# A change to a kernel

A Trainium2 kernel in Tile. Each change is traced through the code before it is run; then its result is given, and at the end why.

## The inputs

From the reference program:

~~~python
D_MODEL = 2048
BATCH = 1
SEQ = 256
DEPTH = 2
N_MIXERS = 2
N_ATTN_LAYERS = (DEPTH + N_MIXERS - 1) // N_MIXERS
N_RNN_LAYERS = DEPTH // N_MIXERS
GRID_W = 64
ROPE_THETA = 10000.0
HEAD_DIM = 128
N_Q_HEADS = D_MODEL // HEAD_DIM
N_KV_HEADS = 4
GQA_GROUP = N_Q_HEADS // N_KV_HEADS
Q_BLOCK = 128
ROPE_AXIS_DIM = HEAD_DIM // 2
ROPE_FREQS = ROPE_AXIS_DIM // 2
QKV_DIM = (N_Q_HEADS + 2 * N_KV_HEADS) * HEAD_DIM
D_RNN = D_MODEL
RNN_BLOCK_W = 256
RNN_BLOCKS = D_RNN // RNN_BLOCK_W
CONV_W = 4
CONV_LEFT = 2
CONV_RIGHT = CONV_W - 1 - CONV_LEFT
LRU_C = 8.0
D_FF = -(-8 * D_MODEL // (3 * 256)) * 256
EPS = 1e-6
kernel_name = "hybrid_axial_gqa_rglru_encoder"
_drawn_inputs = setup_inputs
def setup_inputs(seed: int = 0) -> dict:
    key = jax.random.key(seed)
    ks = jax.random.split(key, 24)
    f32 = jnp.float32
    def nrm(k, shape, fan_in):
        return jax.random.normal(k, shape, f32) * (fan_in ** -0.5)
    def small(k, shape, scale=0.01):
        return jax.random.normal(k, shape, f32) * scale
    u = jax.random.uniform(ks[15], (N_RNN_LAYERS, 2, D_RNN), f32, minval=0.9, maxval=0.999)
    s_lam = u ** (1.0 / LRU_C)
    rnn_lambda = jnp.log(s_lam) - jnp.log1p(-s_lam)
    return {
        "x": jax.random.normal(ks[0], (BATCH, SEQ, D_MODEL), f32),
        "norm_mix": 1.0 + small(ks[1], (DEPTH, D_MODEL), 0.02),
        "norm_ffn": 1.0 + small(ks[2], (DEPTH, D_MODEL), 0.02),
        "attn_w_qkv": nrm(ks[3], (N_ATTN_LAYERS, D_MODEL, QKV_DIM), D_MODEL),
        "attn_q_gain": 1.0 + small(ks[4], (N_ATTN_LAYERS, HEAD_DIM), 0.02),
        "attn_k_gain": 1.0 + small(ks[5], (N_ATTN_LAYERS, HEAD_DIM), 0.02),
        "attn_w_o": nrm(ks[6], (N_ATTN_LAYERS, N_Q_HEADS * HEAD_DIM, D_MODEL), N_Q_HEADS * HEAD_DIM),
        "rnn_w_in": nrm(ks[7], (N_RNN_LAYERS, D_MODEL, 2 * D_RNN), D_MODEL),
        "rnn_conv_w": nrm(ks[8], (N_RNN_LAYERS, CONV_W, D_RNN), CONV_W),
        "rnn_conv_b": small(ks[9], (N_RNN_LAYERS, D_RNN)),
        "rnn_w_a": nrm(ks[10], (N_RNN_LAYERS, 2, RNN_BLOCKS, RNN_BLOCK_W, RNN_BLOCK_W), RNN_BLOCK_W),
        "rnn_b_a": small(ks[11], (N_RNN_LAYERS, 2, D_RNN)),
        "rnn_w_i": nrm(ks[12], (N_RNN_LAYERS, 2, RNN_BLOCKS, RNN_BLOCK_W, RNN_BLOCK_W), RNN_BLOCK_W),
        "rnn_b_i": small(ks[13], (N_RNN_LAYERS, 2, D_RNN)),
        "rnn_lambda": rnn_lambda,
        "rnn_w_out": nrm(ks[14], (N_RNN_LAYERS, D_RNN, D_MODEL), D_RNN),
        "ffn_w_gate": nrm(ks[16], (DEPTH, D_MODEL, D_FF), D_MODEL),
        "ffn_w_up": nrm(ks[17], (DEPTH, D_MODEL, D_FF), D_MODEL),
        "ffn_w_down": nrm(ks[18], (DEPTH, D_FF, D_MODEL), D_FF),
    }
def setup_inputs(seed=0):
    import zlib
    import numpy as np
    out = dict(_drawn_inputs(seed))
    spreads = {}
    factors = {'norm_mix': 3.765,
     'norm_ffn': 2.669,
     'attn_q_gain': 8.0,
     'attn_k_gain': 8.0,
     'rnn_b_a': 44.938,
     'rnn_b_i': 32.626,
     'rnn_conv_b': 3.228}
    for name, (base, spread) in spreads.items():
        noise = np.random.default_rng([zlib.crc32(name.encode()), seed]).standard_normal(out[name].shape)
        drawn = base * np.exp(spread * noise) if base else spread * noise
        out[name] = __import__('jax').numpy.asarray(drawn.astype(out[name].dtype))
    for name, factor in factors.items():
        out[name] = (out[name] * factor).astype(out[name].dtype)
    return out
~~~

## The kernel

This version passes the check below.

~~~python
from contextlib import ExitStack
from functools import partial
import numpy as np
import concourse.bacc as bacc
import concourse.bass as bass
import concourse.tile as tile
from concourse import mybir
from concourse._compat import with_exitstack
from concourse.bass_utils import run_bass_kernel_spmd
F32 = mybir.dt.float32
F32R = mybir.dt.float32r
AF = mybir.ActivationFunctionType
ALU = mybir.AluOpType
AX = mybir.AxisListType
P = 128
S = 256
D = 2048
KT = D // P
NQ = 16
NKV = 4
GROUP = NQ // NKV
NBLK = 8
DFF = 5632
PARTS = [8, 8, 8, 8, 12]
UNIT = 4
SEVEN = (0, 1, 2, 4, 5, 6)
FEWER = {0: (0, 5, 6), 1: (4, 5, 6), 2: (1, 4, 5, 6)}
HALF = 8
CHUNK = HALF * P
WIDE = 512
RING = 5
MORE = 2
RAWS = 3
SCRATCH = 8192
NW = D // WIDE
COMMON = {"ssq", "nm", "nr", "rsq_s"}
EPS = 1e-6
LRU_C = 8.0
GRID_W = 64
WARM = 10
FIRST = 41
ONES = 2
NORM = 9
SPREAD = 26
ROTATE = (6, 10, 14, 18)
KEYS = (46, 49, 52, 55)
USUAL = (17, 22, 18, 9, 9)
EARLY = (32, 31, 30, 28, 26, 24)
LATE = ((10, 23, 15, 13, 9), (5, 18, 17, 9, 5))
GATE_BUFS = 4
FRONT = 5
WHEN = (18, 25, 32, 39, 42, 46, 50, 54, 58, 60, 62, 64, 66, 70, 74)
WHEN_FIRST = (37, 40, 44, 48, 51, 54, 58, 61, 63, 65, 67, 69, 71, 75, 79)
WHEN_LAST = (5, 9, 13, 17, 19, 20, 21, 24, 24, 25, 26, 27, 33, 39, 39)
PK = {}
_o = 0
for _n, _w in (
    ("norm_mix", 32), ("gains", 2), ("norm_ffn", 32), ("conv_w", 64), ("conv_b", 16),
    ("b_a", 32), ("b_i", 32), ("lam", 32),
):
    PK[_n] = _o
    _o += _w
PKW = _o
PK0 = 34
AXES = [64 * a + 32 * h + f for h in range(2) for a in range(2) for f in range(32)]
@with_exitstack
def trunk(ctx, tc, w, out):
    nc = tc.nc
    act, dve, pool, pe, sync = nc.scalar, nc.vector, nc.gpsimd, nc.tensor, nc.sync
    cst = ctx.enter_context(tc.tile_pool(name="cst", bufs=1))
    wp = ctx.enter_context(tc.tile_pool(name="wp", bufs=3))
    xp = ctx.enter_context(tc.tile_pool(name="xp", bufs=16))
    tp = ctx.enter_context(tc.tile_pool(name="tp", bufs=2))
    scope = [tp]
    ps_a = ctx.enter_context(tc.tile_pool(name="ps_a", bufs=4, space=bass.MemoryType.PSUM))
    ps_m = ctx.enter_context(tc.tile_pool(name="ps_m", bufs=4, space=bass.MemoryType.PSUM))
    uid = [0]
    def nm(s):
        uid[0] += 1
        return f"{s}_{uid[0]}"
    def tmp(tag, shape=(P, S), dt=F32, bufs=2):
        pl = tp if tag in COMMON else scope[-1]
        return pl.tile(list(shape), dt, tag=tag, name=nm(tag), bufs=bufs)
    newest = {}
    def follow(i, j):
        tc.add_manual_dep(
            i.ins, j.ins.name,
            mybir.DependencyInfo(mybir.DependencyClass.NoSync, mybir.DependencyReason.DATA),
            reason="order",
        )
    ring, held, ft, ahead, tail, parted = [0], [], [], [], [], []
    def parts(shape):
        n = ring[0] = (ring[0] + 1) % (RING + MORE)
        if ft and n >= RING:
            return [scope[-1].tile(shape, F32R, tag="x" + t, name=nm(t), bufs=MORE) for t in ("hi", "lo")]
        return [wp.tile(shape, F32R, tag=t, name=nm(t), bufs=RING) for t in ("hi", "lo")]
    used = [0]
    def landing(shape):
        n = used[0] = (used[0] + 1) % (RING + RAWS)
        if ft and n >= RING:
            return scope[-1].tile(shape, F32, tag="xraw", name=nm("raw"), bufs=RAWS)
        return wp.tile(shape, F32, tag="raw", name=nm("raw"), bufs=RING)
    def behind(key, i):
        if key in newest:
            follow(i, newest[key])
        newest[key] = i
        for rule in [rule for rule in ahead if key == rule[2]]:
            rule[0] -= 1
            if rule[0] == 0:
                follow(i, rule[1])
                ahead.remove(rule)
    def load_half(src, pieces=1, then=None, transfers=1):
        raw = landing([P, CHUNK])
        hi, lo = parts([P, CHUNK])
        n = src.shape[1]
        for i in range(0, n, n // transfers):
            to = raw.rearrange("p (a b) -> p a b", a=n)[:, i : i + n // transfers, :]
            newest["load"] = sync.dma_start(out=to, in_=src[:, i : i + n // transfers, :])
        for i in range(pieces):
            sl = slice(i * CHUNK // pieces, (i + 1) * CHUNK // pieces)
            if i == pieces - 1 and then:
                then()
            behind("cast", act.copy(hi[:, sl], raw[:, sl]))
            behind("rest", dve.tensor_tensor(lo[:, sl], raw[:, sl], hi[:, sl].bitcast(F32), ALU.subtract))
        for rule in held:
            rule[0] -= 1
            if rule[0] < 0:
                follow(newest[rule[1]], rule[2])
        return hi, lo
    def load_seven(srcs, soon):
        raw = [landing([P, 2, WIDE]) for _ in range(2)]
        for r, src in zip(raw, srcs):
            sync.dma_start(out=r, in_=src)
        (b11, b21), (t1, b22) = ([r[:, j, :] for j in range(2)] for r in raw)
        got = {}
        def two(src, names):
            hi, lo = parts([P, 2, WIDE])
            behind("cast", act.copy(hi, src))
            behind("rest", dve.tensor_tensor(lo, src, hi[:].bitcast(F32), ALU.subtract))
            for j, name in enumerate(names):
                got[name] = hi[:, j, :], lo[:, j, :]
        def combine(o, x, y, op, hi, lo):
            behind("rest", dve.tensor_tensor(o, x, y, op))
            behind("cast", act.copy(hi, o))
            return lambda: behind("rest", dve.tensor_tensor(lo, o, hi.bitcast(F32), ALU.subtract))
        if soon:
            behind("rest", dve.tensor_tensor(t1, b11, t1, ALU.add))
        else:
            pool.dma_start(out=t1, in_=b11, accum_op=ALU.add)
        two(raw[0], ("b11", "b21"))
        two(raw[1], ("t1", "b22"))
        if tail:
            tail.pop(0)()
        one = [tmp(t, (P, WIDE), F32R) for t in ("ohi", "olo")]
        hi, lo = parts([P, 2, WIDE])
        got["t2"] = tuple(one)
        got["t3"], got["t4"] = ((hi[:, j, :], lo[:, j, :]) for j in range(2))
        t2 = b22
        rests = [
            combine(t2, t1, b22, ALU.add, *got["t2"]),
            combine(b11, t2, b11, ALU.subtract, *got["t3"]),
            combine(b21, t2, b21, ALU.add, *got["t4"]),
        ]
        while parted:
            follow(parted.pop(), newest["cast"])
        for rest in rests:
            rest()
        return got
    def halves(src):
        return [src[:, a : a + HALF, :] for a in range(0, KT, HALF)]
    def pairs(src):
        return [src[c] for c in range(src.shape[0])]
    def out_order(src, late=1):
        groups = [pairs(src[g]) for g in range(NW)]
        return sum([g[:-late] for g in groups[:2]] + [g[-late:] for g in groups[:2]] + groups[2:], [])
    def ffn_plan():
        at = np.cumsum([0] + PARTS) // UNIT
        plan = [("unit", i) for i in range(at[1])]
        for p in range(len(PARTS) - 1):
            for n, i in enumerate(range(at[p + 1], at[p + 2])):
                plan.append(("unit", i))
                plan += [("down", (p, g)) for g in range(2 * n, min(2 * n + 2, NW))]
        return plan
    def ffn_order(l):
        seq = []
        for what, i in ffn_plan():
            if what == "down":
                seq += pairs(w[f"w_down{l}_{i[0]}"][i[1]])
                continue
            both = [(w[f"w_gate{l}"][i, c], w[f"w_up{l}"][i, c]) for c in range(KT // 2)]
            seq += sum(([b] if c in (FEWER.get(i, SEVEN)) else list(b) for c, b in enumerate(both)), [])
        return seq + out_order(w[f"w_down{l}_{len(PARTS) - 1}"], UNIT // 2)
    order = [w["w_k"][i] for i in range(2 * KT // 4)]
    order += pairs(w["w_v"][0]) + sum((halves(w["w_q"][h]) for h in range(NQ)), [])
    order += out_order(w["w_o"]) + ffn_order(0)
    for b in range(-1, NBLK):
        xin = range(2 * b + 2, 2 * b + 4) if b + 1 < NBLK else []
        yin = range(KT + 2 * b, KT + 2 * b + 2) if b >= 0 else []
        both = [halves(w["w_in"][c]) for c in (*xin, *yin)]
        order += sum(zip(*both), ()) if b < 0 else sum(both, [])
    order += out_order(w["w_out"]) + ffn_order(1)
    taken, stock = [0], []
    def half():
        return stock.pop(0) if stock else bring()
    def bring():
        n = taken[0]
        taken[0] += 1
        if n == 0:
            return load_half(order[n], 2, first_x, 2)
        if n < KT // 2 and n % 2 == 0:
            load_x(2 * n, 4)
        if n == KT // 2 - 2:
            load_tables()
        got = load_seven(order[n], all(isinstance(o, bass.AP) for o in order[n - 3 : n])) if isinstance(order[n], tuple) else load_half(order[n], 2 if n == 1 else 1)
        g = n - KT // 2 - 1
        if 0 <= g < NW:
            sl = slice(g * WIDE, (g + 1) * WIDE)
            follow(sync.dma_start(out=x_tm[:, :, sl], in_=w["xt"][:, :, sl]), newest["load"])
        g -= 1
        if 0 < g <= NW:
            follow(newest["cast"], newest["square"])
        if 0 <= g < NW:
            token_squares(g)
        return got
    def narrow():
        hi, lo = half()
        return [(hi[:, i * P : (i + 1) * P], lo[:, i * P : (i + 1) * P]) for i in range(HALF)]
    clock = [0]
    waiting = []
    def later(delay, fn):
        waiting.append((clock[0] + delay, fn))
    def step():
        clock[0] += 1
        due = [i for i, (t, _) in enumerate(waiting) if t <= clock[0]]
        if due:
            waiting.pop(due[0])[1]()
    def flush():
        while waiting:
            waiting.pop(0)[1]()
    def new_acc():
        return ps_a.tile([P, 2 * S], F32, tag="acc", name=nm("acc"))
    TURNED = ((0, 0), (0, 1), (1, 1), (1, 0))
    def blocks(acc, wt, xs, k0, total=KT):
        for i in range(0, len(wt), 2):
            last = k0 + i + 2 == total
            for n, (j, part) in enumerate(TURNED):
                k, w, stop = k0 + i + j, wt[i + j][part], last and n == 3
                if part:
                    pe.matmul(acc[:, S:], w, xs[k][:, :S], start=False, stop=stop)
                else:
                    pe.matmul(acc, w, xs[k], start=(k == 0), stop=stop)
                if n % 2:
                    step()
    def project(xs):
        acc = new_acc()
        for k0 in range(0, len(xs), HALF):
            blocks(acc, narrow(), xs, k0, len(xs))
        return acc
    def three(o, hi, lo, x, start, stop):
        pe.matmul(o, hi, x[:, :S], start=start, stop=False)
        pe.matmul(o, hi, x[:, S:], start=False, stop=False)
        pe.matmul(o, lo, x[:, :S], start=False, stop=stop)
    def project_both(xs):
        banks = [new_acc() for _ in range(2)]
        for k0 in range(0, KT, HALF):
            wts = [narrow() for _ in banks]
            for i in range(0, HALF, HALF // 2):
                for bank, wt in zip(banks, wts):
                    blocks(bank, wt[i : i + HALF // 2], xs, k0 + i)
        return banks
    def block(xs, k, a):
        return tuple(xs[k][:, s + a * P : s + (a + 1) * P] for s in (0, S))
    def product(o, x, wt, start, stop):
        (xh, xl), (wh, wl) = x, wt
        pe.matmul(o, xh, wh, start=start, stop=False)
        pe.matmul(o, xl, wh, start=False, stop=False)
        step()
        pe.matmul(o, xh, wl, start=False, stop=stop)
        step()
    def wide(accs, xs, k0, total, fresh=None):
        hi, lo = half()
        fresh = fresh or (k0 == 0, k0 == 0)
        for n in range(4):
            j, a = (n % 2, n // 2) if k0 + 2 == total else (n // 2, n % 2)
            part = [t[:, j * WIDE : (j + 1) * WIDE] for t in (hi, lo)]
            product(accs[a], block(xs, k0 + j, a), part, j == 0 and fresh[a], k0 + j == total - 1)
    def wide_project(xs, total, bank=new_acc):
        accs = [bank() for _ in range(2)]
        for k0 in range(0, total, 2):
            wide(accs, xs, k0, total)
        return accs
    def add_residual(g, accs, norm, store=False, scale=None):
        for a in range(2):
            o = x_tm[:, a, g * WIDE : (g + 1) * WIDE]
            if scale is None:
                dve.tensor_tensor(o, o, accs[a], ALU.add)
            else:
                dve.scalar_tensor_tensor(o, accs[a], scale[:, a : a + 1], o, ALU.mult, ALU.add)
            if store:
                sync.dma_start(out=out[:, a, g * WIDE : (g + 1) * WIDE], in_=o)
        if norm is not None:
            norm.add(g)
    def groups(xs, total, ready, between, done):
        front = [[new_acc() for _ in range(2)] for _ in range(2)]
        for accs in front:
            for k0 in range(0, ready, 2):
                wide(accs, xs, k0, total)
        between()
        for g in range(NW):
            for k0 in range(ready, total, 2) if g < 2 else ():
                wide(front[g], xs, k0, total)
            done(g, front[g] if g < 2 else wide_project(xs, total))
    def output(xs, norm, close):
        def between():
            flush()
            close()
        groups(xs, KT, KT - 2, between, partial(add_residual, norm=norm))
    def evac(acc, tag):
        t = tmp(tag, bufs=4)
        act.copy(t, acc[:, S:])
        dve.tensor_tensor(t, acc[:, :S], t, ALU.add)
        return t
    def split(dst, src, eng=dve):
        (eng.copy if eng is act else eng.tensor_copy)(dst[:, :S], src)
        newest["split"] = dve.tensor_tensor(dst[:, S:], src, dst[:, :S].bitcast(F32), ALU.subtract)
    x_tm = cst.tile([P, 2, D], F32, tag="x", name="x")
    ident = cst.tile([P, P], F32, tag="ident", name="ident")
    pk = cst.tile([P, PKW], F32, tag="pk", name="pk")
    at = ctx.enter_context(ExitStack())
    ap = at.enter_context(tc.tile_pool(name="ap", bufs=2))
    scope.append(ap)
    xq = [ap.tile([P, 4, S], F32, tag=f"xq{k}", name=f"xq{k}", bufs=1) for k in range(KT // 4)]
    cn = ap.tile([P, 2 * S], F32, tag="cn", name="cn", bufs=1)
    ones = cst.tile([P, P], F32, tag="ones", name="ones")
    act.dma_start(out=pk[:, :PK0], in_=w["pk"][:, :PK0])
    pool.memset(ones, 1.0)
    idle = ps_m.tile([P, P], F32, tag="pm", name=nm("pm"))
    for i in range(WARM):
        pe.matmul(idle, ones, ones, start=True, stop=True)
    rope_c, rope_s = cn[:, :S], cn[:, S:]
    def col(name, i):
        o = PK[name] + i
        return pk[:, o : o + 1]
    def turn_blocks(src, engines, own=None, spread=None):
        turned = tmp("one", (P, 2, WIDE), bufs=1)
        own = tmp("two", (P, 2, WIDE), bufs=1) if own is None else own
        dve.transpose(turned, src)
        t = own.rearrange("p a (b c) -> p (a b) c", c=S)
        def move(i):
            of = turned[32 * i : 32 * i + 32].rearrange("p a (k j c) -> p k a j c", k=4, j=4)
            for j in range(4):
                to = t[32 * j : 32 * j + 32].rearrange("p k (a i c) -> p k a i c", a=2, i=4)
                eng = engines[(4 * i + j) % len(engines)]
                m = (eng.copy if eng is act else eng.tensor_copy)(to[:, :, :, i, :], of[:, :, :, j, :])
                if spread is not None:
                    behind("cast", m)
        for i in range(4):
            move(i) if spread is None else spread.append(partial(move, i))
        return t
    class Norm:
        def __init__(self, gname, gofs):
            self.g = (gname, gofs)
            self.xs = []
            self.ss = tmp("ssq", (P, 2, NW))
            self.forms = {}
        def scale(self, src):
            k = len(self.xs)
            g = col(self.g[0], self.g[1] + k)
            t = xp.tile([P, 2 * S], F32R, tag="xg", name=nm("xg"), bufs=16)
            newest["xh"] = act.activation(t[:, :S], src, AF.Copy, scale=g)
            newest["xl"] = dve.scalar_tensor_tensor(
                t[:, S:], src, g, t[:, :S].bitcast(F32), ALU.mult, ALU.subtract
            )
            self.xs.append(t)
        def square(self, g, a):
            sq = tmp("nsq" if not ft else "form", (P, WIDE), bufs=1 if not ft else 2)
            o = x_tm[:, a, g * WIDE : (g + 1) * WIDE]
            return act.activation(sq, o, AF.Square, accum_out=self.ss[:, a, g : g + 1])
        def add(self, g):
            for a in range(2):
                self.square(g, a)
            if g == NW - 1:
                self.finish()
            self.turn(g, (act, pool) if g < NW - 1 else (dve, act, dve, pool))
            if g == NW - 1 and self.g[0] == "norm_mix":
                held.extend([[4, "cast", newest["xh"]], [4, "rest", newest["xl"]]])
        def turn(self, g, engines):
            t = turn_blocks(x_tm[:, :, g * WIDE : (g + 1) * WIDE], engines)
            for k in range(4):
                self.scale(t[:, k, :])
            for i in range(2):
                if self.g[0] == "norm_ffn" and 2 * g + i in SEVEN:
                    self.form(2 * g + i, t[:, 2 * i : 2 * i + 2, :])
        def form(self, c, src):
            v, t = (tmp("form", (P, 2 * S)).rearrange("p (a b) -> p a b", a=n) for n in (2, 4))
            for j in range(2):
                act.activation(v[:, j, :], src[:, j, :], AF.Copy, scale=col(self.g[0], self.g[1] + 2 * c + j))
            (a11, a21), (a12, a22) = ([v[:, j, a * P : (a + 1) * P] for a in range(2)] for j in range(2))
            for i, x, y, op in (
                (0, a21, a22, ALU.subtract), (1, a11, a21, ALU.subtract),
                (2, t[:, 0, :], a11, ALU.subtract), (3, a12, t[:, 2, :], ALU.add),
            ):
                pool.tensor_tensor(t[:, i, :], x, y, op)
            hi, lo = (tmp(f"f{n}", (P, 4, P), F32R, bufs=len(SEVEN)) for n in "hl")
            act.copy(hi, t)
            dve.tensor_tensor(lo, t, hi[:].bitcast(F32), ALU.subtract)
            self.forms[c] = [(hi[:, i, :], lo[:, i, :]) for i in range(4)]
        def mean(self):
            ms = tmp("nm", (P, 2))
            dve.tensor_reduce(ms, self.ss, AX.X, ALU.add)
            return ms
        def finish(self):
            ms = self.mean()
            dve.tensor_scalar(ms, ms, 1.0 / D, EPS, ALU.mult, ALU.add)
            self.r = rsqrt(ms, "nr")
        def spread(self):
            dg, pst = tmp("dg", bufs=1), ps_m.tile([P, 2 * S], F32, tag="pm", name=nm("pm"))
            for a in range(2):
                sl = slice(a * P, a * P + P)
                dve.tensor_scalar(dg[:, sl], ident, self.r[:, a : a + 1], None, ALU.mult)
                pe.matmul(pst[:, sl], ones, dg[:, sl], start=True, stop=True)
            self.row = tmp("row", bufs=1)
            act.copy(self.row, pst[:, :S])
    def rsqrt(v, tag):
        shape = v.shape
        r = tmp(tag, shape)
        t = tmp("rsq_t" if shape[1] == S else "rsq_s", shape)
        table_act(t, v, AF.Ln)
        table_act(r, t, AF.Exp, scale=-0.5)
        dve.tensor_tensor(t, v, r, ALU.mult)
        dve.scalar_tensor_tensor(t, t, -0.5, r, ALU.mult, ALU.mult)
        dve.scalar_tensor_tensor(r, t, 1.5, r, ALU.add, ALU.mult)
        return r
    prev = [None]
    def table_op(i):
        if prev[0] is not None:
            follow(i, prev[0])
        prev[0] = i
    def table_act(*a, **k):
        table_op(act.activation(*a, **k))
    def ln_exp_tables():
        table_op(act.preload_act_table_set("natural_log_exp_and_others"))
    sync.dma_start(out=xq[0][:, :2, :], in_=w["x"][:, :2, :])
    ln_exp_tables()
    n0 = Norm("norm_mix", 0)
    def load_x(k0, n):
        a = k0 % 4
        sync.dma_start(out=xq[k0 // 4][:, a : a + n, :], in_=w["x"][:, k0 : k0 + n, :])
        for k in range(k0, k0 + n):
            n0.scale(xq[k // 4][:, k % 4, :])
    def first_x():
        for k in range(2):
            n0.scale(xq[0][:, k, :])
        follow(newest["xh"], newest["cast"])
        load_x(2, 2)
    eb = ap.tile([P, S], F32, tag="eb", name="eb", bufs=1)
    ebt = ap.tile([P, 2], F32, tag="ebt", name="ebt", bufs=1)
    gq = ap.tile([P, 1], F32, tag="gq", name="gq", bufs=1)
    rope = []
    r_t = []
    def token_squares(g):
        for a in range(2):
            newest["square"] = n0.square(g, a)
            follow(newest["square"], newest["cast"])
    def load_tables():
        sync.dma_start(out=cn, in_=w["cn"][:, : 2 * S])
        sync.dma_start(out=ident, in_=w["cn"][:, 2 * S :])
        dve.tensor_scalar(gq, col("gains", 0), float(P) ** -0.5, None, ALU.mult)
        tabs = [ap.tile([P, S], F32, tag=f"rope{k}", name=f"rope{k}", bufs=1) for k in range(2)]
        for t, src in zip(tabs, (rope_c, rope_s)):
            act.activation(t, src, AF.Copy, scale=gq)
        for src in (rope_c, rope_s):
            act.activation(src, src, AF.Copy, scale=col("gains", 1))
        rope.extend([tabs, (rope_c, rope_s)])
    def first_rms():
        ms = n0.mean()
        dve.tensor_scalar(ebt, ms, EPS / D, EPS * EPS, ALU.mult, ALU.add)
        dg = eb
        for a in range(2):
            dve.tensor_scalar(dg[:, a * P : (a + 1) * P], ident, ebt[:, a : a + 1], None, ALU.mult)
        dve.tensor_scalar(ms, ms, 1.0 / D, EPS, ALU.mult, ALU.add)
        r_t.append(rsqrt(ms, "rt0"))
        keys_values()
        def over_tokens():
            pst = ps_m.tile([P, 2 * S], F32, tag="pm", name=nm("pm"))
            for a in range(2):
                sl = slice(a * P, a * P + P)
                pe.matmul(pst[:, sl], ones, dg[:, sl], start=True, stop=True)
            act.copy(eb, pst[:, :S])
        later(ONES, over_tokens)
    k_acc = [new_acc() for _ in range(NKV)]
    for i in range(2 * KT // 4):
        wt = narrow()
        for k in (0, 2):
            for j in range(2):
                blocks(k_acc[2 * (i % 2) + j], wt[4 * j + k : 4 * j + k + 2], n0.xs, 4 * (i // 2) + k)
    later(FIRST, first_rms)
    def rope_sum(y, tabs, dst, eng=pool):
        c, s = tabs
        b = tmp("hb")
        for i in range(2):
            j = 1 - i
            eng.tensor_tensor(b[64 * j : 64 * j + 64], y[64 * i : 64 * i + 64], s[64 * i : 64 * i + 64], ALU.mult)
        eng.tensor_tensor(dst, y, c, ALU.mult)
        eng.tensor_tensor(dst, dst, b, ALU.add)
    def key(h, acc):
        y = evac(acc, "hy")
        sq = tmp("hsq" if h < 2 else "hq")
        pair = tmp("pr", (P, 2, S)) if h % 2 == 0 else None
        kf.extend([pair[:, i, :] for i in range(2)] if pair is not None else [])
        def rotate():
            act.activation(sq, y, AF.Square)
            rope_sum(y, rope[1], kf[h], dve)
        def stage():
            pst = ps_m.tile([P, 2 * S], F32, tag="pm", name=nm("pm"))
            pe.matmul(pst[:, :S], ones, sq, start=True, stop=True)
            v = tmp("fg")
            dve.scalar_tensor_tensor(v, pst[:, :S], 1.0 / P, eb, ALU.mult, ALU.add)
            dve.tensor_tensor(kf[h], kf[h], rsqrt(v, "fu"), ALU.mult)
            split(kT[h], kf[h])
        later(ROTATE[h], rotate)
        later(KEYS[h], stage)
    kf = []
    kT, vt, v_all = [], [], []
    def keys_values():
        kv = [ap.tile([P, 2, 2 * S], F32R, tag=f"xq{k}", name=f"kv{k}", bufs=1) for k in range(KT // 4)]
        kT.extend(kv[h // 2][:, h % 2, :] for h in range(NKV))
        v_all.extend(t.rearrange("p h (a b d) -> p a b h d", a=2, b=2) for t in kv[2:])
        vt.extend(v_all[h // 2][:, :, :, h % 2, :] for h in range(NKV))
    for h in range(NKV):
        key(h, k_acc[h])
    for a, acc in enumerate(wide_project(n0.xs, KT)):
        r = r_t[0][:, a : a + 1]
        for src, v in zip(acc.rearrange("p (t h d) -> t p h d", t=2, h=2), v_all):
            act.activation(v[:, 0, a], src, AF.Copy, scale=r)
            dve.scalar_tensor_tensor(v[:, 1, a], src, r, v[:, 0, a].bitcast(F32), ALU.mult, ALU.subtract)
    sync.dma_start(out=pk[:, PK0:], in_=w["pk"][:, PK0:])
    def attend(h, acc, dst):
        late = h >= NQ - 1
        eng = dve if late else pool
        d_sum, d_sc, d_turn, d_val, d_split = LATE[h - NQ] if h >= NQ - 2 else USUAL
        if h < len(EARLY):
            d_sc = EARLY[h]
        g = h // GROUP
        y = evac(acc, "hy")
        q = tmp("hq")
        rope_sum(y, rope[0], q, eng)
        qs = tmp("qs", (P, 2 * S), F32R)
        ms = tmp("ms", (P, 2))
        factor = []
        def sums():
            yt = ps_m.tile([P, 2, P], F32, tag="pm", name=nm("pm"))
            for a in range(2):
                pe.transpose(yt[:, a, :], y[:, a * P : (a + 1) * P], ident)
            for a in range(2):
                act.activation(yt[:, a, :], yt[:, a, :], AF.Square, accum_out=ms[:, a : a + 1])
            v = tmp("hv2", (P, 2))
            dve.scalar_tensor_tensor(v, ms, 1.0 / P, ebt, ALU.mult, ALU.add)
            factor.append(rsqrt(v, "hf2"))
        def scores():
            sc = ps_m.tile([P, 2, S], F32, tag="pm", name=nm("pm"))
            for a in range(2):
                three(sc[:, a, :], qs[:, a * P : (a + 1) * P], qs[:, S + a * P : S + (a + 1) * P], kT[g], True, True)
            f = factor.pop()
            mx = tmp("mx", (P, 2))
            dve.tensor_reduce(mx, sc, AX.X, ALU.max, negate=True)
            ahead.append([4, dve.tensor_tensor(mx, mx, f, ALU.mult), "rest"])
            pr = tmp("pr", (P, 2, S))
            sm = tmp("sm", (P, 2))
            for a in range(2):
                o = slice(a, a + 1)
                table_act(pr[:, a, :], sc[:, a, :], AF.Exp, bias=mx[:, o], scale=f[:, o], accum_out=sm[:, o])
            rs = tmp("rs", (P, 2))
            ahead.append([5, dve.reciprocal(rs, sm), "rest"])
            for a in range(2):
                divided = act.activation(pr[:, a, :], pr[:, a, :], AF.Copy, scale=rs[:, a : a + 1])
            ahead.append([5, divided, "cast"])
            def turn():
                pt = ps_m.tile([P, 2, S], F32, tag="pm", name=nm("pm"))
                for b in range(2):
                    for a in range(2):
                        pe.transpose(pt[:, b, a * P : (a + 1) * P], pr[:, a, b * P : (b + 1) * P], ident)
                pT = tmp("pT", (P, 2, 2 * S), F32R)
                ahead.append([4, act.copy(pT[:, :, :S], pt), "cast"])
                rest = dve.tensor_tensor(pT[:, :, S:], pt, pT[:, :, :S].bitcast(F32), ALU.subtract)
                ahead.append([4, rest, "rest"])
                def values():
                    po = ps_m.tile([P, 2 * S], F32, tag="pm", name=nm("pm"))
                    for b in range(2):
                        three(po[:, :S], vt[g][:, 0, b, :], vt[g][:, 1, b, :], pT[:, b, :], b == 0, b == 1)
                    split(dst, po[:, :S], act)
                later(d_val, values)
            later(d_turn, turn)
        later(d_split, partial(split, qs, q))
        later(d_sum, sums)
        later(d_sc, scores)
    def act_four():
        return xp.tile([P, UNIT, 2 * S], F32R, tag="act", name=nm("act"), bufs=4)
    def act_tiles(n):
        return [t[:, i, :] for t in [act_four() for _ in range(n // UNIT)] for i in range(UNIT)]
    o_t = act_tiles(NQ)
    for h in range(NQ):
        attend(h, project(n0.xs), o_t[h])
    cs = cst.tile([P, 32], F32, tag="cs", name="cs")
    ncs = cst.tile([P, 32], F32, tag="ncs", name="ncs")
    def decay_constants():
        lam = pk[:, PK["lam"] : PK["lam"] + 32]
        e, s, s2, q = (tmp(f"lr{i}", (P, 32), bufs=1) for i in range(4))
        dve.tensor_scalar(s, lam, -1.0, None, ALU.mult)
        dve.tensor_tensor(e, lam, s, ALU.max)
        table_act(e, e, AF.Exp, scale=-1.0)
        dve.tensor_scalar(s2, e, 2.0, None, ALU.add)
        dve.reciprocal(s2, s2)
        dve.tensor_tensor(e, e, s2, ALU.mult)
        dve.tensor_tensor(s2, e, e, ALU.mult)
        dve.tensor_scalar(q, s2, 2.0 / 15.0, 2.0 / 13.0, ALU.mult, ALU.add)
        for d in (11, 9, 7, 5, 3, 1):
            dve.tensor_tensor(q, q, s2, ALU.mult)
            dve.tensor_scalar(q, q, 2.0 / d, None, ALU.add)
        dve.tensor_tensor(q, q, e, ALU.mult)
        dve.scalar_tensor_tensor(q, s, 0.0, q, ALU.max, ALU.add)
        dve.tensor_scalar(cs, q, LRU_C, None, ALU.mult)
        dve.tensor_scalar(ncs, q, -LRU_C, None, ALU.mult)
    def begin_ffn():
        scope.pop()
        ft.append(ExitStack())
        scope.append(ft[0].enter_context(tc.tile_pool(name="fp", bufs=2)))
    def end_attention():
        decay_constants()
        at.close()
        begin_ffn()
    nf = Norm("norm_ffn", 0)
    output(o_t, nf, end_attention)
    def ffn(norm, nxt):
        def bank():
            return ps_m.tile([P, 2 * S], F32, tag="pm", name=nm("pm"))
        def unit(seven, beside, engines, soon, early):
            xs, r = norm.xs, [norm.r[:, a : a + 1] for a in range(2)]
            m1, p5, p6, p7 = (bank() for _ in range(4))
            c11, c21, c12, c22 = (new_acc() for _ in range(4))
            new = [m1, p5, p7, p6, c11, c21, c12, c22]
            def fresh(o):
                n = len(new)
                new[:] = [b for b in new if b is not o]
                return len(new) < n
            one, h = (tmp(n, (P, 2, WIDE), bufs=1) for n in ("one", "two"))
            (base, u), (v, x) = ([t[:, a, :] for a in range(2)] for t in (one, h))
            def sums():
                follow(act.copy(base, m1), newest["cast"])
                first = dve.tensor_tensor(u, base, p6, ALU.add)
                if early:
                    follow(first, newest["rest"])
                dve.tensor_tensor(v, u, p5, ALU.subtract)
                dve.tensor_tensor(u, u, p7, ALU.add)
                ahead.append([2, dve.tensor_tensor(x, u, p5, ALU.subtract), "rest"])
            for c in range(KT // 2):
                if c not in seven:
                    for pair in ((c11, c21), (c12, c22)):
                        wide(pair, xs, 2 * c, KT, [fresh(o) for o in pair])
                        if tail and pair[0] is c11 and (c > seven[-1] or tail[0] in wholes):
                            tail.pop(0)()
                        if pair[0] is c11 and c == seven[-1] + 1:
                            stock.extend([bring() for _ in range(3 if early else 0)])
                            sums()
                    continue
                wt, end = half(), c == seven[-1]
                n1, n3, n2, n4 = norm.forms[c]
                a11, a12, a22 = block(xs, 2 * c, 0), block(xs, 2 * c + 1, 0), block(xs, 2 * c + 1, 1)
                for o, y, b in (
                    (m1, a11, "b11"), (c11, a12, "b21"), (p5, n1, "t1"), (c12, n4, "b22"),
                    (p6, n2, "t2"), (p7, n3, "t3"), (c21, a22, "t4"),
                ):
                    product(o, y, wt[b], fresh(o), end and any(o is m for m in (m1, p5, p7, p6)))
            for o, y, b in ((base, base, c11), (u, u, c21)):
                features = dve.tensor_tensor(o, y, b, ALU.add)
            for a, (o, y, b) in enumerate(((base, v, c12), (u, x, c22))):
                table_act(o, o, AF.Silu, scale=r[a])
                last = dve.tensor_tensor(y, b, y, ALU.subtract)
            dve.tensor_tensor(h, h, one, ALU.mult)
            ahead.extend([[1 if soon else 3, features, "rest"], [2 if soon else 4, last, "rest"]])
            t, ht = act_four(), turn_blocks(h, engines, h, tail if beside else None)
            def whole():
                act.copy(t[:, :, :S], ht)
                dve.tensor_tensor(t[:, :, S:], ht, t[:, :, :S].bitcast(F32), ALU.subtract)
            if beside:
                wholes.append(whole)
                tail.append(whole)
            else:
                whole()
            return [t[:, k, :] for k in range(UNIT)]
        wholes = []
        hid = [[] for _ in PARTS]
        ends = np.cumsum(PARTS) // UNIT
        for what, i in ffn_plan():
            if what == "unit":
                hid[int(np.searchsorted(ends, i, "right"))] += unit(FEWER.get(i, SEVEN), i < ends[-1] - 1, (act,) if i < ends[-1] - 1 else (act, dve), i == 0, 0 < i < ends[0])
            else:
                while any(t in wholes[: ends[i[0]]] for t in tail):
                    tail.pop(0)()
                for a, acc in enumerate(wide_project(hid[i[0]], PARTS[i[0]], bank)):
                    t = tmp("form", (P, WIDE))
                    m = act.activation(t, acc, AF.Copy, scale=norm.r[:, a : a + 1])
                    if i[1] % 2:
                        parted.append(m)
                    pool.dma_start(out=x_tm[:, a, i[1] * WIDE : (i[1] + 1) * WIDE], in_=t, accum_op=ALU.add)
        if nxt is not None:
            ln_exp_tables()
        groups(hid[-1], PARTS[-1], PARTS[-1] - UNIT, lambda: None, partial(add_residual, norm=nxt, store=nxt is None, scale=norm.r))
        scope.pop()
        ft.pop().close()
    nr = Norm("norm_mix", KT)
    ffn(nf, nr)
    rt = ctx.enter_context(ExitStack())
    scope.append(rt.enter_context(tc.tile_pool(name="rp", bufs=2)))
    later(SPREAD, nr.spread)
    def conv_branch(ct, bank, first=False):
        t, run = evac(bank, "ev"), bank[:, S:]
        b = tmp("cb", (P, S + 4))
        pool.memset(b[:, 0:2], 0.0)
        pool.memset(b[:, S + 2 : S + 4], 0.0)
        dve.tensor_tensor(b[:, 2 : S + 2], t, nr.row, ALU.mult)
        xc = tmp("xc", bufs=4)
        tap = act.activation(run, b[:, 0:S], AF.Identity, bias=col("conv_b", ct), scale=col("conv_w", ct))
        for k in range(1, 4):
            o = xc if k == 3 else run
            dve.scalar_tensor_tensor(o, b[:, k : k + S], col("conv_w", KT * k + ct), run, ALU.mult, ALU.add)
        xs = tmp("xs", (P, 2 * S), F32R, bufs=4)
        split(xs, xc)
        if first:
            ahead.extend([[FRONT, tap, "cast"], [FRONT, newest["split"], "rest"]])
        return xc, xs
    def gelu_branch(ct):
        bank = project(nr.xs)
        y = tmp("gl") if ct >= KT - 2 else bank[:, S:]
        dve.tensor_tensor(y, evac(bank, "ev"), nr.row, ALU.mult)
        return y
    gate_w = {}
    def load_gates(n, queue=sync):
        if n >= 4 * NBLK:
            return
        b, g = divmod(n, 4)
        lo = tmp("glo", (P, 4, P), F32R, bufs=GATE_BUFS)
        hi = tmp("ghi", (P, 4, P), F32R, bufs=GATE_BUFS)
        raw = tmp("graw", (P, 4, P), bufs=GATE_BUFS)
        queue.dma_start(out=raw, in_=w["w_gates"][b, :, 4 * g : 4 * g + 4, :])
        pool.tensor_copy(hi, raw)
        pool.tensor_tensor(lo, raw, hi[:].bitcast(F32), ALU.subtract)
        gate_w[n] = hi, lo
    class Block:
        def __init__(self, b):
            self.b = b
            self.eng = pool if b < NBLK - 1 else dve
            self.xcs, self.ys = [], []
            self.gate, self.th, self.hs = {}, {}, {}
        def gelu(self):
            for y in self.ys:
                table_act(y, y, AF.Gelu_apprx_tanh)
        def gates(self, g):
            b = self.b
            hi, lo = gate_w.pop(4 * b + g)
            pst = ps_m.tile([P, 2 * S], F32, tag="pm", name=nm("pm"))
            for j in range(2):
                o = pst[:, j * S : (j + 1) * S]
                for k in range(2):
                    m = 2 * k + j
                    x = self.xcs[k][1]
                    three(o, hi[:, m, :], lo[:, m, :], x, k == 0, k == 1)
            load_gates(4 * b + g + GATE_BUFS)
            for j in range(2):
                bias = col("b_a" if g < 2 else "b_i", (g % 2) * KT + 2 * b + j)
                sg = tmp(f"sg{g}")
                table_act(sg, pst[:, j * S : (j + 1) * S], AF.Sigmoid, bias=bias)
                if g >= 2:
                    pool.tensor_tensor(sg, sg, self.xcs[j][0], ALU.mult)
                else:
                    self.th[g, j] = pst[:, j * S : (j + 1) * S]
                    c = g * KT + 2 * b + j
                    table_act(self.th[g, j], sg, AF.Tanh, scale=cs[:, c : c + 1])
                self.gate[g, j] = sg
        def decay(self, d, j):
            a, th, c = self.gate[d, j], self.th[d, j], d * KT + 2 * self.b + j
            table_act(a, a, AF.Exp, scale=ncs[:, c : c + 1])
            q = tmp("sq", bufs=4)
            act.activation(q, a, AF.Square)
            dve.scalar_tensor_tensor(th, q, 1.0, th, ALU.add, ALU.mult)
        def scan(self, d, j):
            a, th = self.gate[d, j], self.th[d, j]
            table_act(th, th, AF.Sqrt)
            dve.tensor_tensor(th, th, self.gate[2 + d, j], ALU.mult)
            h = tmp("h", bufs=4)
            if d == 0:
                dve.tensor_tensor_scan(h, a, th, 0.0, ALU.mult, ALU.add)
            else:
                dve.tensor_tensor_scan(h[:, ::-1], a[:, ::-1], th[:, ::-1], 0.0, ALU.mult, ALU.add)
                self.eng.tensor_tensor(self.hs[j], self.hs[j], h, ALU.add)
            self.hs.setdefault(j, h)
        def finish(self, j):
            y = self.ys[j]
            dve.tensor_tensor(y, self.hs[j], y, ALU.mult)
            split(g_t[2 * self.b + j], y)
    g_t = act_tiles(KT)
    units = [(d, j) for j in range(2) for d in range(2)]
    blk = nxt = None
    for b in range(-1, NBLK):
        blk, nxt = nxt, Block(b + 1) if b + 1 < NBLK else None
        if b > 0:
            held.clear()
        if blk:
            work = [partial(blk.gates, g) for g in range(4)]
            work += [partial(blk.decay, *u) for u in units]
            work += [partial(blk.scan, *u) for u in units]
            work += [blk.gelu] + [partial(blk.finish, j) for j in range(2)]
            when = WHEN_LAST if not nxt else WHEN if b else WHEN_FIRST
            for t, fn in zip(when, work):
                later(t, fn)
        if nxt:
            banks = [] if blk else project_both(nr.xs)
            nxt.xcs = [conv_branch(2 * b + 2 + i, banks[i] if banks else project(nr.xs), not blk) for i in range(2)]
            if not blk:
                for g in range(GATE_BUFS):
                    load_gates(g, pool)
        if blk:
            blk.ys = [gelu_branch(2 * b + i) for i in range(2)]
    def end_recurrence():
        ln_exp_tables()
        rt.close()
        begin_ffn()
    nf = Norm("norm_ffn", KT)
    output(g_t, nf, end_recurrence)
    ffn(nf, None)
def _tiles(a):
    k, n = a.shape
    return np.ascontiguousarray(a.reshape(k // P, P, n // P, P).transpose(2, 1, 0, 3))
def _wide(a):
    k, n = a.shape
    return np.ascontiguousarray(a.reshape(k // (2 * P), 2, P, n // WIDE, WIDE).transpose(3, 0, 2, 1, 4))
def _feat(a):
    return a.reshape(-1, P).T
def _consts():
    f = np.float32
    nf = P // 4
    freqs = f(10000.0) ** (-np.arange(nf, dtype=f) / f(nf))
    p = np.array(AXES)
    t = np.arange(S)
    axis, half, fr = p // 64, (p % 64) // 32, freqs[p % 32]
    pos = np.where(axis[:, None] == 0, (t // GRID_W)[None, :], (t % GRID_W)[None, :]).astype(f)
    ang = pos * fr[:, None]
    sgn = np.where(half == 0, f(1.0), f(-1.0))[:, None]
    eye = np.eye(P, dtype=f)
    return np.ascontiguousarray(np.concatenate([np.cos(ang), np.sin(ang) * sgn, eye], 1).astype(f))
def kernel(**inp):
    inp = {k: np.asarray(v) for k, v in inp.items()}
    pk = np.concatenate(
        [
            _feat(inp["norm_mix"]), np.stack([inp["attn_q_gain"][0], inp["attn_k_gain"][0]], 1)[AXES],
            _feat(inp["norm_ffn"]), _feat(inp["rnn_conv_w"][0]),
            _feat(inp["rnn_conv_b"][0]), _feat(inp["rnn_b_a"][0]), _feat(inp["rnn_b_i"][0]),
            _feat(inp["rnn_lambda"][0]),
        ],
        1,
    )
    w_qkv = inp["attn_w_qkv"][0]
    heads = np.arange((NQ + NKV) * P).reshape(-1, P)[:, AXES].reshape(-1)
    w_qk, w_v = w_qkv[:, heads], w_qkv[:, (NQ + NKV) * P :]
    w_k = w_qk[:, NQ * P :].reshape(4, 4, P, 2, 2, P).transpose(0, 3, 2, 4, 1, 5)
    w_k = np.ascontiguousarray(w_k).reshape(8, P, HALF, P)
    arr = {
        "x": np.ascontiguousarray(inp["x"][0].reshape(S, KT, P).transpose(2, 1, 0)),
        "xt": np.ascontiguousarray(inp["x"][0].reshape(2, P, D).transpose(1, 0, 2)),
        "pk": np.ascontiguousarray(pk),
        "cn": _consts(),
        "w_q": _tiles(w_qk[:, : NQ * P]),
        "w_v": _wide(w_v),
        "w_k": w_k,
        "w_o": _wide(inp["attn_w_o"][0]),
        "w_in": _tiles(inp["rnn_w_in"][0]),
        "w_out": _wide(inp["rnn_w_out"][0]),
    }
    gates = np.concatenate([inp["rnn_w_a"][0], inp["rnn_w_i"][0]], 0)
    gates = gates.reshape(4, NBLK, 2, P, 2, P).transpose(1, 3, 0, 2, 4, 5)
    arr["w_gates"] = np.ascontiguousarray(gates).reshape(NBLK, P, 16, P)
    for l in range(2):
        for m in ("gate", "up"):
            arr[f"w_{m}{l}"] = _wide(inp[f"ffn_w_{m}"][l])
        r0 = 0
        for p, n in enumerate(PARTS):
            arr[f"w_down{l}_{p}"] = _wide(inp["ffn_w_down"][l][r0 * P : (r0 + n) * P])
            r0 += n
    nc = bacc.Bacc("TRN2", target_bir_lowering=False, num_devices=1, dynamic_dma_scratch_size=SCRATCH)
    w = {n: nc.dram_tensor(f"in_{n}_dram", a.shape, F32, kind="ExternalInput").ap() for n, a in arr.items()}
    out = nc.dram_tensor("out_0_dram", (P, 2, D), F32, kind="ExternalOutput").ap()
    with tile.TileContext(nc, schedule_with_timeline_sim=True) as tc:
        with tc.manual_schedule(engines={mybir.EngineType.PE}):
            trunk(tc, w, out)
    r = run_bass_kernel_spmd(nc, [{f"in_{n}_dram": a for n, a in arr.items()}], core_ids=[0])
    got = np.asarray(r.results[0]["out_0_dram"])
    return np.ascontiguousarray(got.transpose(1, 0, 2)).reshape(1, S, D)
~~~

## The check

Each version is built for the chip and then run in the instruction-level simulator with its race detector on. The run must end, and the outputs must be finite and agree with the reference within bounds. A version can fail by a data race, a semaphore race, a deadlock, NaN or inf, wrong values, a read of memory that it has not written, or a refusal by the build. The simulator fills memory that was never written with NaN and refuses most reads of bytes that still belong to an earlier tile. Tile gives a tile its slot at its first write; tiles of one tag take their slots in the order in which the code first writes them, while other ready work may be reordered; a deadlock over slots is found when the kernel is built.

## Change 1, to the kernel above

~~~diff
--- before.py
+++ after.py
@@ -645,14 +645,18 @@
                 return len(new) < n
             one, h = (tmp(n, (P, 2, WIDE), bufs=1) for n in ("one", "two"))
             (base, u), (v, x) = ([t[:, a, :] for a in range(2)] for t in (one, h))
+            def link(i):
+                if early:
+                    follow(i, chain[-1])
+                    chain.append(i)
+                return i
             def sums():
+                chain.append(newest["rest"])
                 follow(act.copy(base, m1), newest["cast"])
-                first = dve.tensor_tensor(u, base, p6, ALU.add)
-                if early:
-                    follow(first, newest["rest"])
-                dve.tensor_tensor(v, u, p5, ALU.subtract)
-                dve.tensor_tensor(u, u, p7, ALU.add)
-                ahead.append([2, dve.tensor_tensor(x, u, p5, ALU.subtract), "rest"])
+                link(dve.tensor_tensor(u, base, p6, ALU.add))
+                link(dve.tensor_tensor(v, u, p5, ALU.subtract))
+                link(dve.tensor_tensor(u, u, p7, ALU.add))
+                ahead.append([2, link(dve.tensor_tensor(x, u, p5, ALU.subtract)), "rest"])
             for c in range(KT // 2):
                 if c not in seven:
                     for pair in ((c11, c21), (c12, c22)):
@@ -672,23 +676,26 @@
                 ):
                     product(o, y, wt[b], fresh(o), end and any(o is m for m in (m1, p5, p7, p6)))
             for o, y, b in ((base, base, c11), (u, u, c21)):
-                features = dve.tensor_tensor(o, y, b, ALU.add)
+                features = link(dve.tensor_tensor(o, y, b, ALU.add))
             for a, (o, y, b) in enumerate(((base, v, c12), (u, x, c22))):
                 table_act(o, o, AF.Silu, scale=r[a])
-                last = dve.tensor_tensor(y, b, y, ALU.subtract)
+                newest["end"] = last = link(dve.tensor_tensor(y, b, y, ALU.subtract))
             dve.tensor_tensor(h, h, one, ALU.mult)
-            ahead.extend([[1 if soon else 3, features, "rest"], [2 if soon else 4, last, "rest"]])
+            counts = (1, 2) if soon else (2, 2) if early else (3, 4)
+            ahead.extend([n, i, "rest"] for n, i in zip(counts, (features, last)))
             t, ht = act_four(), turn_blocks(h, engines, h, tail if beside else None)
             def whole():
                 act.copy(t[:, :, :S], ht)
-                dve.tensor_tensor(t[:, :, S:], ht, t[:, :, :S].bitcast(F32), ALU.subtract)
+                lo = dve.tensor_tensor(t[:, :, S:], ht, t[:, :, :S].bitcast(F32), ALU.subtract)
+                if beside:
+                    follow(lo, newest["end"])
             if beside:
                 wholes.append(whole)
                 tail.append(whole)
             else:
                 whole()
             return [t[:, k, :] for k in range(UNIT)]
-        wholes = []
+        wholes, chain = [], []
         hid = [[] for _ in PARTS]
         ends = np.cumsum(PARTS) // UNIT
         for what, i in ffn_plan():
~~~

### Trace

1. The diff, hunk by hunk.
   - `link(i)`: when `early`, adds an edge from `chain[-1]` to `i`, then appends `i`.
   - `sums()`: appends `newest["rest"]` to `chain`. The four DVE operations on `u`, `v`, `u`, `x` (tiles "one" and "two", banks p5, p6, p7) pass through `link`.
   - The feature adds (banks c11, c21) and the subtractions (banks c12, c22) pass through `link`. The subtractions also set `newest["end"]`.
   - The `ahead` counts become (1, 2), (2, 2) or (3, 4).
   - `whole()`: the low-part subtraction, which reads `ht` and writes the "act" tile, gains `follow(lo, newest["end"])` when `beside`.
   - `chain` is created beside `wholes`. No shape, tag, size or operand changes, so no space sum is needed.

2. Which units are early? PARTS is [8, 8, 8, 8, 12] and UNIT is 4, so `ends` is 2, 4, 6, 8, 11. `0 < i < ends[0]` selects unit 1 only. `beside` is `i < 10`, so units 0 to 9 defer their `whole`.

3. Does `chain[-1]` exist at the first link? `sums` appends before its first `link`, and it is traced at `c == seven[-1] + 1`. For unit 1, `seven` is (4, 5, 6), so this is c = 7, before the feature adds. `chain` is a list created before the unit loop runs, and the closure finds it. This place closes. For other units `link` returns its argument unchanged.

4. Can the chain order of unit 1 contradict data order? It runs: u = base + p6, v = u - p5, u += p7, x = u - p5, base += c11, u += c21, v = c12 - v, x = c22 - x. Each data predecessor on DVE stands earlier in this same order. The head follows the last rest of the three `bring()` calls, which is the edge the old `early` branch had. Those are plain halves: the second half for unit 1's c = 7 and two for unit 2's c = 0. Their rests need only their landing and part tiles, whose earlier users are matmuls already ahead in PE order. The chain by itself makes no cycle.

5. Do the new counts (2, 2) close a loop? After unit 1, `stock` holds two halves, used at c = 0 of unit 2. The next `bring()` is at c = 1, a `load_seven` whose three predecessors in `order` are APs, so `soon` is true. Its first "rest" is the t1 addition and its second is the low part of `raw[0]`. That second one now waits for both `features` and `last` of unit 1. `last` needs c22, whose final matmuls use a half already in stock, not this load. So the counts hold back only later weights, and this suspicion closes.

6. Which value does `newest["end"]` have when each `whole` is traced? The intention would be the unit's own last subtraction, so the queue `tail` must be followed by hand. At the end of unit 0, `turn_blocks(h, engines, h, tail)` appends four moves, and `tail.append(whole)` adds a fifth entry: m0, m1, m2, m3, whole0.

7. Unit 1, c = 0 to 3: these are outside `seven`. The condition `(c > seven[-1] or tail[0] in wholes)` is false, since c is at most 3 and `tail[0]` is m0. No pop occurs. At c = 4, 5, 6 `half()` finds an empty stock and calls `load_seven`, which runs `tail.pop(0)()` once each: m0, m1, m2. At c = 7 `c > 6` holds after the c11 pair, and m3 is popped. The three `bring()` calls are plain loads and pop nothing. Then `sums()` is traced. whole0 is still in `tail` when unit 1 ends.

8. Unit 1 then sets `newest["end"]` to its own x = c22 - x and appends its own entries: whole0, m0', m1', m2', m3', whole1. In unit 2, c = 0 is not in (1, 4, 5, 6), and `tail[0] in wholes` is true after the c11 pair, so whole0 is traced there. Its new edge therefore makes the low-part subtraction of unit 0 follow the last subtraction of unit 1, not that of unit 0.

9. For comparison, unit 2 is a middle trip: it pops m0' at c = 1, m1' at 4, m2' at 5, m3' at 6, and whole1 at c = 7 before unit 2's own `sums()` and subtractions. There `newest["end"]` is still unit 1's, which is whole1's own unit. The later units with six or seven `load_seven` calls also pop the previous whole before setting a new "end". At the end unit 9's whole is popped in the same manner during unit 10, with "end" from unit 9. Only whole0 is displaced.

10. Does the displaced edge contradict a slot? In `unit`, `one, h = (tmp(n, (P, 2, WIDE), bufs=1) for n in ("one", "two"))`. `turn_blocks` receives `h` as `own`, and `t = own.rearrange(...)` is returned as `ht`. So whole0's `dve.tensor_tensor(t[:, :, S:], ht, ...)` reads unit 0's "two" tile. That tile can be released only after this read.

11. Unit 1's `h` has the same tag with one slot. Its first write is v = u - p5 inside `sums()`, so this write needs the release of unit 0's tile, and hence whole0's subtraction. Before the change that was satisfiable: whole0 depended only on unit 0's moves and an "act" slot, and DVE and ACT work may be reordered although whole0 is traced later. Only PE is under `manual_schedule`.

12. With the edge the circle is: whole0's low part waits for unit 1's x = c22 - x. That waits for x = u - p5, which lives in unit 1's "two" tile and also, through `link`, follows v = u - p5. The first write of that tile waits for unit 0's "two" slot. That slot waits for whole0's low part. A NoSync edge emits no semaphore, yet it still constrains the order in which the scheduler may place DVE instructions, so no reordering can escape.

13. The circle does not depend on timing. It is formed in `ffn(nf, nr)`, the first layer, before any value can be compared. No new unordered access or unwritten read appears: edges were only added, and each operand is as before. The forecast is that slot allocation during the build finds no way to give unit 1's `h` its slot, and reports a deadlock.

Verdict before the run: it deadlocks (chance of passing: 3 in 100).

### Result

The version deadlocked.

~~~text
DeadlockException: Deadlock detected!
Tile raw_874_4193 (needed by I-4195, InstDMACopy from kernel.py::133) is waiting for a slot of tag 'xraw' of pool 'fp' (bufs=3); all of that tag's slots are held by raw_842_4019, raw_845_4037, raw_848_4055.
Tile raw_864_4142 (needed by I-4144, InstDMACopy from kernel.py::133) is waiting for a slot of tag 'raw' of pool 'wp' (bufs=5); all of that tag's slots are held by raw_832_3968, raw_833_3969, raw_851_4073, raw_854_4091, raw_855_4092.
Tile two_753_3567 (needed by I-3907, InstTensorTensor from kernel.py::657) is waiting for a slot of tag 'two' of pool 'fp' (bufs=1); all of that tag's slots are held by two_681_3221.
Tile acc_826_3936 (needed by I-3942, InstMatmult from kernel.py::275) is waiting for a slot of tag 'acc' of pool 'ps_a' (bufs=4); all of that tag's slots are held by acc_748_3562, acc_749_3563, acc_750_3564, acc_751_3565.
If the tiles on a line above must be live at the same time, raise bufs= for their tag or give some of them another tag.
  line 899, in kernel: with tile.TileContext(nc, schedule_with_timeline_sim=True) as tc:
~~~

## Trying a fix

Steps 8 and 10 to 12 found it. two_753_3567 is unit 1's "two" tile, first written by I-3907; its one slot is held by two_681_3221, unit 0's. The late lookup of newest["end"] must be replaced by each unit's own last subtraction, bound when the unit is traced.

~~~diff
--- before.py
+++ after.py
@@ -680,5 +680,5 @@
             for a, (o, y, b) in enumerate(((base, v, c12), (u, x, c22))):
                 table_act(o, o, AF.Silu, scale=r[a])
-                newest["end"] = last = link(dve.tensor_tensor(y, b, y, ALU.subtract))
+                last = link(dve.tensor_tensor(y, b, y, ALU.subtract))
             dve.tensor_tensor(h, h, one, ALU.mult)
             counts = (1, 2) if soon else (2, 2) if early else (3, 4)
@@ -689,5 +689,5 @@
                 lo = dve.tensor_tensor(t[:, :, S:], ht, t[:, :, :S].bitcast(F32), ALU.subtract)
                 if beside:
-                    follow(lo, newest["end"])
+                    follow(lo, last)
             if beside:
                 wholes.append(whole)
~~~

Each `whole` now names the `last` of its own call of `unit`. Its low part already depends on that subtraction through the product, the transpose and the moves, so the edge adds no new order and cannot hold the slot. The chain of unit 1 and the counts (2, 2) remain new to the schedule; the chain does not contradict data order, and the counts hold back only later weights. A second fault hidden there is possible but looks unlikely. Chance of passing: 91 in 100.

The patched version passed the check.

The patched version passed the build and the simulator's check, and was not run on a chip. Naming `last` cures the fault and gives up nothing; `link` and the counts (2, 2) stay, though no run tested them alone. The try's "must be replaced" is too strong. `lo` already depends on its own unit's last subtraction through its data, so deleting `follow(lo, newest["end"])` would remove the wrong edge as well.

## Why change 1 failed

The rule is the check's: a tile gets its slot at its first write. Where that write needs the slot of an older tile, an ordering edge that makes the older tile's last reader wait for work behind the write can never be met. The edge comes from the code. Before the change, `whole` carried no such edge: its low part needed only data of its own unit and an "act" slot, so it could be placed ahead of unit 1's first write to "two", although it is traced later.

On a chip. The build stops while the instructions are being ordered, so no program exists and nothing reaches a chip.

The trace in hindsight. The forecast was right, by the real cause. Steps 7 and 8 decided it by counting three seven-product loads and one c = 7 pop against five entries; steps 10 to 12 closed the circle through the one "two" slot.

Step 9 is false in "six or seven `load_seven` calls": `SEVEN` is (0, 1, 2, 4, 5, 6), so each unit after unit 2 makes six. Its conclusion stands, since six calls cover the five entries. The result also settles step 12's point that the added edge binds the scheduler's placement. Step 4 is inexact where it says that the earlier users of the landing tiles are matmuls: casts and rests read those tiles, and only the part tiles feed matmuls.

The patched version keeps the whole chain of step 4 and the counts (2, 2) of step 5 and passed, so neither closes a loop in this build. No step rested on left-out lines, and no second fault showed.

To carry over. When an ordering edge is added inside deferred code and its target is a mutable "latest" entry, count the queue to find which instruction it names when traced. Then check whether that instruction, itself or through what it waits for, needs a slot which the deferred read still holds.
